# A change to a kernel

A Trainium2 kernel in Tile. Each change is traced through the code before it is run; then its result is given, and at the end why.

## The inputs

From the reference program:

~~~python
D_MODEL = 1024
BATCH = 1
SEQ = 256
DEPTH = 1
CHUNK = 64
Q_BLOCK = 128
SSD_INNER = D_MODEL // 2
SSD_HEAD_DIM = 64
SSD_HEADS = SSD_INNER // SSD_HEAD_DIM
SSD_GROUPS = 2
SSD_STATE = 128
SSD_CONV = 4
SSD_BC = SSD_GROUPS * SSD_STATE
XBC_DIM = SSD_INNER + 2 * SSD_BC
MLA_V = 64
MLA_HEADS = (D_MODEL - SSD_INNER) // MLA_V
MLA_NOPE = 64
MLA_ROPE = 32
Q_LORA = 384
KV_LORA = 256
ROPE_BASE = 10000.0
MIX_WIDTH = SSD_INNER + MLA_HEADS * MLA_V
OFF_Z = 0
OFF_XBC = OFF_Z + SSD_INNER
OFF_DT = OFF_XBC + XBC_DIM
OFF_QA = OFF_DT + SSD_HEADS
OFF_KVA = OFF_QA + Q_LORA
OFF_KR = OFF_KVA + KV_LORA
IN_COLS = OFF_KR + MLA_ROPE
N_EXPERTS = 32
TOP_K = 4
D_FF_EXPERT = 1024
SWIGLU_LIMIT = 7.0
SWIGLU_ALPHA = 1.702
MOE_BLOCK = 256
NORM_EPS = 1e-6
MAX_STREAM_OFFSET = 16384
kernel_name = 'hybrid_ssd_mla_moe_stream_block'
~~~

The reference program's inputs, by name, type and shape:

~~~text
x: float32 [1, 256, 1024]
c: float32 [1, 1024]
positions: int32 [1, 256]
w_ada: float32 [1, 1024, 6144]
b_ada: float32 [1, 6144]
pre_mix_norm: float32 [1, 1024]
w_in: float32 [1, 1024, 2216]
conv_w: float32 [1, 4, 1024]
conv_b: float32 [1, 1024]
dt_bias: float32 [1, 8]
a_log: float32 [1, 8]
d_skip: float32 [1, 8]
ssd_norm: float32 [1, 512]
q_a_norm: float32 [1, 384]
w_q_up: float32 [1, 384, 768]
kv_a_norm: float32 [1, 256]
w_kv_up: float32 [1, 256, 1024]
mla_norm: float32 [1, 512]
w_out: float32 [1, 1024, 1024]
post_mix_norm: float32 [1, 1024]
pre_ffn_norm: float32 [1, 1024]
w_router: float32 [1, 1024, 32]
b_router: float32 [1, 32]
w_gate_up: float32 [1, 32, 1024, 2048]
b_gate_up: float32 [1, 32, 2048]
w_down: float32 [1, 32, 1024, 1024]
b_down: float32 [1, 32, 1024]
post_ffn_norm: float32 [1, 1024]
~~~

## The kernel

This version passes the check below. Parts that the changes do not touch are left out, as marked.

~~~python
import math
from contextlib import ExitStack
import numpy as np
import concourse.bass as bass
import concourse.tile as tile
from concourse import mybir
F32 = mybir.dt.float32
F32R = mybir.dt.float32r
BF = mybir.dt.bfloat16
I32 = mybir.dt.int32
U32 = mybir.dt.uint32
AF = mybir.ActivationFunctionType
OP = mybir.AluOpType
AX = mybir.AxisListType
PSUM = bass.MemoryType.PSUM
D = 1024
S = 256
P = 128
TT = S // P
KT = D // P
# ... lines 21 to 23 left out
FF = 1024
FT = FF // P
CAP = 64
OV = 32
EPS = 1e-6
# ... lines 29 to 37 left out
def constants():
    c = np.zeros((P, IDW + CEND), np.float32)
    i = np.arange(P)
    same = (i[:, None] // CHUNK) == (i[None, :] // CHUNK)
# ... lines 42 to 48 left out
    c[:, CIO : CIO + CAP] = 1.0 + np.arange(CAP)[None, :]
# ... lines 50 to 56 left out
RING = 7
PAIRS = (("w0", "w1"), ("w2", "w3"), ("w4", "w5"), ("w6", "x0"), ("f2", "f3"), ("f4", "f5"), ("f0", "f6"), ("f7", "f8"), ("v1", "v3"))
HALF = {t: (i, j) for i, p in enumerate(PAIRS) for j, t in enumerate(p)}
class Stream:
    def __init__(self, alloc, tags):
        self.alloc, self.free, self.todo, self.held = alloc, list(tags), [], {}
        self.idle, self.pairs, self.want_small = {"x0"}, [], 0
    def want(self, name, load, pair=False):
        self.want_small += not pair
        self.todo.append((name, load, pair))
# ... lines 67 to 95 left out
    def done(self, name):
        self.add(self.held.pop(name)[1])
    def add(self, *tags):
        for t in tags:
            if isinstance(t, int):
                self.pairs.append(t)
            elif self.want_small and t[0] == "w":
# ... lines 103 to 106 left out
def body(ctx, tc, a, out, ne=NE):
    nc = tc.nc
    V, A, G, T, SP = nc.vector, nc.scalar, nc.gpsimd, nc.tensor, nc.sync
    sb = ctx.enter_context(tc.tile_pool(name="sb", bufs=1))
    whole = {}
    def tl(shape, name, tag=None, dt=F32):
        tag = tag or name
        if tag not in HALF:
            return sb.tile(shape, dt, tag=tag, name=name)
        i, j = HALF[tag]
        if i not in whole:
            whole[i] = pair(i, "".join(PAIRS[i]))
        return part_of(whole[i], j, shape)
# ... lines 120 to 129 left out
        return sb.tile([P, 4096], F32, tag=f"pair{tag}", name=name) if isinstance(tag, int) else tl([P, 2048], name, tag)
    idf = tl([P, IDW], "ident")
    A.dma_start(idf, a["cst"][:, 0:IDW])
    ident, freq = idf[:, :P], idf[:, P:]
    early = tl([E_END, P], "early")
    SP.dma_start(early[E_C : E_C + 8, :], a["c"].rearrange("b (k q) -> (b k) q", q=P))
    SP.dma_start(early[E_PM : E_PM + 8, :], a["pre_mix_norm"].rearrange("l (k q) -> (l k) q", q=P))
    SP.dma_start(early[E_B1 : E_B1 + 16, :], a["b_ada"][:, 0:2048].rearrange("l (k q) -> (l k) q", q=P))
# ... lines 138 to 140 left out
    x = tl([P, TT, D], "x")
    for t in range(TT):
        SP.dma_start(x[:, t, :], a["x"].rearrange("b (t p) d -> p (b t) d", p=P)[:, t, :])
# ... lines 144 to 151 left out
    wr = v2[:, 1792:2048].rearrange("p (k e) -> p k e", k=KT)
    bgr = tl([P, 4, P], "bgr")
    g1b = tl([P, D], "g1b")
    small = []
    def side(dst, src):
        small.append((dst, src))
    def rows(r, src, n):
        side(prm[r : r + n, :], src.rearrange("l (k q) -> (l k) q", q=P))
# ... lines 160 to 162 left out
    for r, src, n in ((0, a["b_ada"][:, 3072:5120], 8), (8, a["pre_ffn_norm"], 4)):
        side(prm2[r : r + n, :], src.rearrange("l (k q) -> (l k) q", q=2 * P))
# ... lines 165 to 168 left out
    for j, n in enumerate(("dt_bias", "a_log", "d_skip")):
        side(hd[:, j, :], a[n].to_broadcast([P, NH]))
    for j, o in enumerate((2048, 2560, 5120, 5632)):
        side(badd[32 * j : 32 * j + 1, :], a["b_ada"][:, o : o + 512])
    side(brt, a["b_router"].to_broadcast([P, NE]))
    side(wr.rearrange("p (j r) e -> p j (r e)", r=2), a["w_router"].rearrange("l (j p r) e -> p (l j) (r e)", p=P, r=2))
    side(bgr.rearrange("p r q -> p (r q)"), a["b_gate_up"].rearrange("l e (m q) -> (l e m) q", q=4 * P))
    side(g1b, a["post_mix_norm"].to_broadcast([P, D]))
    st_ = Stream(buffer, [f"w{j}" for j in range(RING)])
# ... lines 178 to 183 left out
    w_gu = a["w_gate_up"].rearrange("l e (j p r) c -> (l e) p j (r c)", p=P, r=2)
    w_dn = a["w_down"].rearrange("l e (j p r) c -> (l e) p j r c", p=P, r=4)
    def ld(view, src):
        def f(t):
            SP.dma_start(view(t), src)
        return f
    def want_mod(h, ks):
        for k0 in ks:
            def f(t, k0=k0):
                tv = t.rearrange("p (k s c) -> p k s c", k=2, s=2)
                for s in range(2):
                    SP.dma_start(tv[:, :, s, :], w_adh[:, k0 : k0 + 2, s, h, :])
            st_.want(f"mod{h}{k0}", f)
# ... lines 197 to 204 left out
    def ld_nat(k0):
        def f(t):
            tv = natv(t)
            SP.dma_start(tv[:, :, 0:392], w_in[:, k0 : k0 + 2, 1536:1928])
            SP.dma_start(tv[:, :, 392:424], w_in[:, k0 : k0 + 2, 2184:2216])
            SP.dma_start(tv[:, :, 424:680], w_in[:, k0 : k0 + 2, 1928:2184])
        return f
    def some(n):
        for _ in range(min(n, len(small))):
            dst, src = small.pop(0)
            def f(dst=dst, src=src):
                tc.keep_in_program_order(SP.dma_start(dst, src))
            st_.side(f)
    want_mod(0, (0, 2, 4, 6))
    for q in range(4):
        st_.want(f"xbc{2 * q}", ld(halves, w_in[:, 2 * q : 2 * q + 2, 512:1536]))
        if q < 2:
            want_mod(1, (4 * q,))
        st_.want(f"nat{2 * q}", ld_nat(2 * q))
        if q < 2:
            want_mod(1, (4 * q + 2,))
    some(8)
    for k0 in range(0, KT, 4):
        st_.want(f"z{k0}", ld(zv, w_in[:, k0 : k0 + 4, 0:512]))
    wq1 = v3[:, 0:768]
    side(wq1, w_q[:, 2, :])
    small.insert(0, small.pop())
    st_.want("wq0", ld(qv, w_q[:, 0:2, :]))
    some(4)
    st_.want("wkv", ld(halves, w_kv))
    some(2)
    def want_wo(*ks):
        for k0 in ks:
            st_.want(f"wo{k0}", ld(halves, w_out[:, k0 : k0 + 2, :]))
    for r in (1, 2):
        want_wo(*{2: (4, 6)}.get(r, ()))
        for k in range(KT):
            st_.want(f"ada{r}{k}", ld(lambda t: t, w_ada[:, k, 2048 * r : 2048 * r + 2048]))
            some(1)
# ... lines 244 to 272 stand in the diff
    onesb = tl([P, P], "onesb", dt=BF)
    V.memset(onesb, 1.0)
    epsc = tl([P, 1], "epsc")
    V.memset(epsc, EPS)
    epsw = tl([P, 1], "epsw")
    halfpi = tl([P, 1], "halfpi")
    V.memset(halfpi, math.pi / 2)
    scr = tl([P, 512], "scr", dt=BF)
    prT = tl([P, P], "prT")
    biasT = tl([P, 4 * P], "biasT")
    gate = tl([P, TT, NE], "gate")
    rkp = tl([P, TT, NE], "rkp")
    cnt = tl([1, NE], "cnt", dt=I32)
    md2 = tl([P, 2, KT], "md2")
    def d_of(q):
        return slice(256 * (q // 2) + q % 2, 256 * (q // 2) + 256, 2)
    def col(r):
        return prT[:, r : r + 1]
    def rstd_of(ss, n, width, name, r=None):
        m = tl([P, n], name + "m")
        A.activation(m, ss, AF.Sqrt, bias=epsc, scale=1.0 / width)
# ... lines 294 to 297 left out
    with ExitStack() as fc:
        ps = fc.enter_context(tc.tile_pool(name="ps", bufs=1, space=PSUM))
        turn = {}
        def bank(name, tag="A"):
            return ps.tile([P, 512], F32, tag=tag, name=name, bufs={"A": 4, "B": 2, "Z": 2}[tag])
        def two(shape, name):
            turn[name] = 1 - turn.get(name, 1)
            return tl(shape, name, f"{name}{turn[name]}")
        flip = [0]
        def evac(dst, src, eng=None):
# ... lines 308 to 310 left out
            if eng == "v":
                V.tensor_copy(dst, src)
            else:
                A.copy(dst, src)
        def transpose_rows(src, nk, evac_fn, tag, first=0):
            for k0 in range(first, nk, 2):
                b = bank("tr", tag)
                bv = b.rearrange("p (k t q) -> p k t q", k=2, t=TT)
                n = min(2, nk - k0)
                for k in range(n):
                    for t in range(TT):
                        T.transpose(bv[:, k, t, :], src[:, t, (k0 + k) * P : (k0 + k + 1) * P], ident)
                evac_fn(k0, n, b)
        pt = bank("pt", "B")
        T.transpose(pt[:, :E_END], early, ident[:E_END, :E_END])
        prE = tl([P, E_END], "prE")
        V.tensor_copy(prE, pt[:, :E_END])
        cact = tl([P, KT], "cact")
        A.activation(cact, prE[:, E_C : E_C + KT], AF.Silu)
        crep = v2[:, 1536:1792].rearrange("p (k e) -> p k e", k=KT)
        V.tensor_copy(crep, cact[:, :, None].to_broadcast([P, KT, 32]))
# ... lines 332 to 339 left out
        V.tensor_scalar(kk, kk, MAGIC, None, op0=OP.subtract)
        rest = 2 * math.pi
        for j, bits in enumerate((7, 9, 11, 24)):
            if j < 3:
                q = 2.0 ** (math.floor(math.log2(rest)) - bits + 1)
                cj = math.floor(rest / q) * q
            else:
                cj = float(np.float32(rest))
            rest -= cj
            V.scalar_tensor_tensor(ang, kk, -cj, ang, op0=OP.mult, op1=OP.add)
        V.tensor_scalar(ang, ang, 0.5, None, op0=OP.mult)
# ... lines 351 to 354 left out
        A.activation(ch_, ang, AF.Sin, bias=halfpi, scale=-1.0)
        cos = tl([P, TT, 16], "cos")
        sin = tl([P, TT, 16], "sin")
        V.scalar_tensor_tensor(sin, sh_, 2.0, ch_, op0=OP.mult, op1=OP.mult)
        V.scalar_tensor_tensor(cos, sh_, -2.0, sh_, op0=OP.mult, op1=OP.mult)
        V.tensor_scalar(cos, cos, 1.0, None, op0=OP.add)
        ssx = tl([P, TT], "ssx")
        xn = tl([P, TT, D], "xn", "f0")
        for t in range(TT):
            A.activation(xn[:, t, :], x[:, t, :], AF.Square, accum_out=ssx[:, t : t + 1])
        rx = rstd_of(ssx, TT, D, "rx")
        for t in range(TT):
            A.activation(xn[:, t, :], x[:, t, :], AF.Copy, scale=rx[:, t : t + 1])
        hT = tl([P, KT, S], "hT", "f1")
        hThl = pair(4, "hThl", F32R)
        hTh, hTl = (part_of(hThl, j, [P, KT, S]) for j in range(2))
        transpose_rows(xn, KT, lambda k0, n, b: evac(hT[:, k0 : k0 + n, :].rearrange("p k s -> p (k s)"), b[:, : n * S], "a"), "A")
        def split(w, i, n=2048, eng=V, parts=1, heng=A, own=None):
# ... lines 373 to 375 left out
            for i in range(parts):
                sl = slice(i * n // parts, (i + 1) * n // parts)
                if heng is A:
                    A.copy(hi[:, sl], w[:, sl])
                else:
                    tc.keep_in_program_order(heng.tensor_copy(hi[:, sl], w[:, sl]))
                eng.tensor_tensor(lo[:, sl], w[:, sl], hi[:, sl], op=OP.subtract)
# ... lines 383 to 387 left out
        a1 = tl([P, KT], "a1")
# ... lines 389 to 396 left out
        def mod_sum(h):
            b = bank("mo", "Z")
            for k0 in range(0, KT, 2):
                w = st_.take(f"mod{h}{k0}").rearrange("p (k s c) -> p k s c", k=2, s=2)
                for k in range(2):
                    for s in range(2):
                        o = 64 * k + 32 * s
                        T.matmul(b[o : o + 32, :], crep[:, k0 + k, :], w[:, k, s, :], start=k0 == 0, stop=k0 == KT - 2)
                st_.done(f"mod{h}{k0}")
            sums[h] = two([P, 512], "md")
            A.copy(sums[h], b)
        def mod_use(h):
            for j in range(4):
                T.matmul(mc[:, 8 * h + 2 * j : 8 * h + 2 * j + 2], sums[h][:, j * P : (j + 1) * P], sel, start=h + j == 0, stop=True,
                         skip_group_check=True)
            half = two([P, 2, 4], "mh")
            ksl = slice(4 * h, 4 * h + 4)
# ... lines 414 to 416 left out
            for j in range(4):
                k = 4 * h + j
                A.activation(hTh[:, k, :], hT[:, k, :], AF.Identity, bias=half[:, 0, j : j + 1], scale=a1[:, k : k + 1])
# ... lines 420 to 423 left out
        def split_xbc(q):
            w = [halves(v) for v in split(st_.take(f"xbc{2 * q}"), 5 + q % 2, parts=2)]
            st_.done(f"xbc{2 * q}")
            return w
        def in_xbc(q, w):
            k0 = 2 * q
            for k in (0, 1):
                for ct in range(8):
                    mm3(pa[ct // 2][:, ct % 2, :], [v[:, k, ct * P : (ct + 1) * P] for v in w], (hTh[:, k0 + k, :], hTl[:, k0 + k, :]),
                        k0 + k == 0 and ct % 2 == 0, k0 + k == KT - 1, skip_group_check=True)
        def split_nat(q):
            w = [natv(v) for v in split(st_.take(f"nat{2 * q}"), 7, 1360, eng=G)]
            st_.done(f"nat{2 * q}")
            return w
        def in_nat(q, w):
            k0 = 2 * q
            for k in (0, 1):
                for t in range(TT):
                    h = [v[:, k0 + k, t * P : (t + 1) * P] for v in (hTh, hTl)]
                    mm3(pn[t][:, :424], h, [v[:, k, 0:424] for v in w], k0 + k == 0 and t == 1, k0 + k == KT - 1, skip_group_check=True)
                    mm3(pn[2][:, t * 256 : t * 256 + 256], h, [v[:, k, 424:680] for v in w], k0 + k + t == 0, k0 + k == KT - 1,
                        skip_group_check=True)
# ... lines 446 to 462 left out
        T.transpose(pt[:, :R_END], prm[:R_END, :], ident[:R_END, :R_END])
        for r in range(2):
            T.transpose(pt[:, R_END + 12 * r : R_END + 12 * r + 12], prm2[:, r::2], ident[:12, :12])
# ... lines 466 to 470 left out
        for t in range(TT):
            V.tensor_copy(qkn[:, t, :QL], pn[t][:, 8 : 8 + QL])
            A.copy(qkn[:, t, QL:], pn[2][:, t * 256 : t * 256 + 256])
        ssq = tl([P, 2 * TT], "ssq")
        dtk = tl([P, TT, 40], "dtk")
        for t in range(TT):
            A.activation(scr[:, :QL], qkn[:, t, :QL], AF.Square, accum_out=ssq[:, t : t + 1])
            A.activation(scr[:, :KVL], qkn[:, t, QL:], AF.Square, accum_out=ssq[:, TT + t : TT + t + 1])
            V.tensor_copy(dtk[:, t, 0:8], pn[t][:, 0:8])
            V.tensor_copy(dtk[:, t, 8:40], pn[t][:, 392:424])
        ordered = tc.manual_schedule(engines={mybir.EngineType.PE})
        ordered.__enter__()
        qkT = part_of(qk, 1, [P, 5, S])
        def ev_gain(k0, n, b):
            for k in range(n):
                r = R_QA + k0 + k
                A.activation(qkT[:, k0 + k, :], b[:, k * S : (k + 1) * S], AF.Copy, scale=col(r))
# ... lines 488 to 490 left out
        def gate_in(k0):
            zc = zv(st_.take(f"z{k0 - k0 % 4}"))[:, k0 % 4 : k0 % 4 + 2, :]
# ... lines 493 to 495 left out
            A.copy(zt[:, 0], zc)
            G.tensor_tensor(zt[:, 1], zc, zt[:, 0], op=OP.subtract)
            if k0 % 4 == 2:
                st_.done(f"z{k0 - 2}")
            for k in range(2):
                for t in range(TT):
                    mm3(pz[t], [v[:, k0 + k, t * P : (t + 1) * P] for v in (hTh, hTl)], [zt[:, j, k, :] for j in range(2)], k0 + k == 0, k0 + k == KT - 1)
            if k0 == KT - 2:
# ... lines 504 to 506 left out
        def rope(dst, src, t, n, cos, sin):
            cb = cos[:, t, None, :].to_broadcast([P, n, 16])
            sb_ = sin[:, t, None, :].to_broadcast([P, n, 16])
            ts_ = [two([P, 4, 16], f"ro{m}_")[:, :n, :] for m in range(1, 5)]
# ... lines 511 to 516 left out
        def q_up(t, h):
# ... lines 518 to 522 left out
            bv = b[:, :384].rearrange("p (h c) -> p h c", h=4)
# ... lines 524 to 528 left out
        def kv_up(t, h):
# ... lines 530 to 533 left out
            bv = b.rearrange("p (h c) -> p h c", h=4)
# ... lines 535 to 539 left out
        ms = []
# ... lines 541 to 543 left out
        def weighed(k):
            w = st_.take(f"ada1{k}")
            for h in range(2):
                sl = slice(1024 * h, 1024 * h + 1024)
# ... lines 548 to 555 left out
        def ada(n=1):
            for _ in range(min(n, len(rows_left))):
# ... lines 558 to 560 left out
                done = (r, k) in ((1, 0), (2, KT - 1))
# ... lines 562 to 647 left out
        def qk_tr(h0):
            for src, dst in ((qn, qT), (kn, kT)):
                b = bank("qkt")
                bv = b.rearrange("p (h t q) -> p h t q", h=2, t=TT)
# ... lines 652 to 657 left out
        on = onx[:, 0:1024].rearrange("p (t c) -> p t c", t=TT)
# ... lines 659 to 661 left out
        at, prs = [], {}
        def score(i):
# ... lines 664 to 666 left out
            bv = b.rearrange("p (h k) -> p h k", h=per)
# ... lines 668 to 672 left out
            pr = two([P, 512], "pr")
            for h in range(per):
                A.activation(pr[:, h * kl : (h + 1) * kl], bv[:, h, :], AF.Exp, bias=mx[:, h : h + 1], scale=SCALE,
                             accum_out=den[:, t, h0 + h : h0 + h + 1])
            prs[i] = pr
        def turn_p(i):
            pr, tb = prs[i], at[3]
# ... lines 680 to 721 left out
        bn = tl([P, TT, 256], "bn")
# ... lines 723 to 725 left out
        def xc_tr(ct):
            b = bank("xt", "B")
            bv = b.rearrange("p (t c q) -> p t c q", t=TT, c=2)
# ... lines 729 to 740 left out
        def cb():
            b = bank("cb", "B")
            for t in range(TT):
                for g in range(2):
                    ts_ = slice(t * P, (t + 1) * P)
# ... lines 746 to 748 left out
        def state(c):
# ... lines 750 to 755 left out
            bv = heads(b)
# ... lines 757 to 777 left out
        def decay(t, h0):
            md = (two([P, 512], "md") if t == 0 else onx[:, 1024 + 128 * h0 : 1536 + 128 * h0]).rearrange("p (h l) -> p h l", h=4)
            b = bank("rr", "B")
            bv = b.rearrange("p (h l) -> p h l", h=4)
# ... lines 782 to 800 left out
        def ev_mix(off, r):
            def f(k0, n, b):
                for k in range(n):
                    h, bk = mixh[:, off + k0 + k, :], b[:, k * S : (k + 1) * S]
                    A.activation(h, bk, AF.Copy, scale=col(r + k0 + k))
# ... lines 806 to 808 left out
        def part(k, i, own=None):
            wo[k] = [halves(v) for v in split(st_.take(f"wo{k}"), i, parts=4, eng=G, heng=G if k >= 4 else A, own=own)]
            st_.done(f"wo{k}")
        def proj(t, h, ks):
            for k in ks:
                mm3(pm[2 * t + h], [v[:, k, t * P : (t + 1) * P] for v in (mixh, mixl)],
                    [v[:, k % 2, h * 512 : h * 512 + 512] for v in wo[k - k % 2]], k == 4, k == 3)
        tiles = [(t, h) for t in range(TT) for h in range(2)]
        def spread(dst, r, j):
            for h in range(2):
                b = bank("bc", "Z")
                T.matmul(b, ones[32 * (j + h) : 32 * (j + h) + 1, :], ms[r][32 * (j + h) : 32 * (j + h) + 1, :], start=True, stop=True)
                V.tensor_tensor(dst[:, h * 512 : h * 512 + 512], b, dst[:, h * 512 : h * 512 + 512], op=OP.mult)
        s2, a2 = md2[:, 0, :], md2[:, 1, :]
        wra = tl([P, KT, NE], "wra")
        def columns():
            b2 = prT[:, R_B2 : R_B2 + 16].rearrange("p (r h q) -> p r h q", r=2, h=2)
            for r in range(2):
                b = bank("mt2", "Z")
                for q in range(4):
                    T.transpose(b[:, q * P : (q + 1) * P], ms[r][:, d_of(q)], ident)
                bv = b.rearrange("p (q j m) -> p j q m", q=4, j=4)[:, 2 - 2 * r : 4 - 2 * r, :, 0]
                V.tensor_tensor(md2[:, r, :].rearrange("p (h q) -> p h q", h=2), bv, b2[:, r], op=OP.add)
            V.scalar_tensor_tensor(a2, a2, 1.0, prT[:, R_PF : R_PF + KT], op0=OP.add, op1=OP.mult)
            V.tensor_tensor(wra, wr, a2[:, :, None].to_broadcast([P, KT, NE]), op=OP.mult)
        def shift_logits():
            sw = tl([P, KT, NE], "sw", "prm")
            V.tensor_tensor(sw, wr, s2[:, :, None].to_broadcast([P, KT, NE]), op=OP.mult)
# ... lines 837 to 839 left out
            T.matmul(b[:, :NE], ones, sr, start=True, stop=True)
            V.tensor_tensor(brt, b[:, :NE], brt, op=OP.add)
        def bias_columns():
            pt = bank("pt", "B")
            bq = bgr.rearrange("p r q -> p (r q)")
            for r in range(4):
                T.transpose(pt[:, r * P : (r + 1) * P], bq[:, r::4], ident)
            evac(biasT.rearrange("p (n r) -> p r n", r=4), pt.rearrange("p (r n) -> p r n", r=4))
        def half_logits(src, h, tag, eng):
            b = bank("x2t", "B")
            for q in range(4):
                T.transpose(b[:, q * P : (q + 1) * P], src[:, h * 512 : h * 512 + 512][:, d_of(q)], ident)
# ... lines 852 to 857 left out
        def warm(n):
            b = bank("warm", "B")
            for _ in range(n):
                T.matmul(b, onesb, scr, start=True, stop=True)
# ... lines 862 to 936 left out
        part(0, 6, "f1")
# ... lines 938 to 948 left out
        spread(g1b, 0, 0)
# ... lines 950 to 955 left out
        st_.add(5)
# ... lines 957 to 966 left out
        def rstd2(ss, r):
            V.tensor_scalar(ss[:, 0:1], ss[:, 0:1], 1.0 / D, EPS, op0=OP.mult, op1=OP.add)
            A.activation(r, ss[:, 1:2], AF.Sqrt, bias=ss[:, 0:1], scale=1.0 / D)
            V.reciprocal(r, r)
        def mixed(t, h):
            sl = slice(h * 512, h * 512 + 512)
            A.activation(scr, pm[2 * t + h], AF.Square, accum_out=ssm[:, t, h : h + 1])
            V.tensor_tensor(pgs[t][:, sl], pm[2 * t + h], g1b[:, sl], op=OP.mult)
        def residual(t):
            rm = tl([P, 1], f"rm{t}")
            rstd2(ssm[:, t, :], rm)
            for h in range(2):
                sl = slice(h * 512, h * 512 + 512)
                V.scalar_tensor_tensor(x[:, t, sl], pgs[t][:, sl], rm, x[:, t, sl], op0=OP.mult, op1=OP.add)
                A.activation(scr, x[:, t, sl], AF.Square, accum_out=ss2[:, t, h : h + 1])
# ... lines 982 to 984 left out
        def chosen(t):
# ... lines 986 to 988 left out
            V.tensor_tensor(eq[:, t], cst[:, CE : CE + NE, None].to_broadcast([P, NE, 4]), ixf[:, t, None, :].to_broadcast([P, NE, 4]), op=OP.is_equal)
            with nc.allow_low_precision(reason="zeros and ones"):
# ... lines 991 to 1003 left out
        st_.add(4, 6, 7)
# ... lines 1005 to 1011 left out
        use = [half_logits(x[:, 1, :], h, f"pr{h}", "va"[h]) for h in range(2)]
# ... lines 1013 to 1015 left out
        st_.add(8)
        logits(1)
        chosen(1)
        warm(6)
        rank(1)
        pc_ = bank("ct")
        for t in range(TT):
            T.matmul(pc_[0:1, 0:NE], onesb[:, 0:1], mskb[:, t, :], start=t == 0, stop=t == TT - 1)
        tc.keep_in_program_order(V.tensor_copy(cnt, pc_[0:1, 0:NE]))
    mp = ctx.enter_context(tc.tile_pool(name="mp", bufs=1, space=PSUM))
    acc = tl([P, TT, D], "acc", "f1")
    iota = cst[:, CIO : CIO + CAP]
    def gather(e):
        oh = tl([P, TT, CAP], "oh", f"oh{e % 2}")
        for t in range(TT):
            V.tensor_scalar(oh[:, t, :], iota, rkp[:, t, e : e + 1], r2[:, t : t + 1], op0=OP.is_equal, op1=OP.mult)
        pg = mp.tile([P, 512], F32, tag="sm", name="pg")
        for t in range(TT):
            for h in range(2):
                T.matmul(pg[64 * h : 64 * h + 64, :], oh[:, t, :], x[:, t, h * 512 : h * 512 + 512], start=t == 0, stop=t == TT - 1)
# ... lines 1036 to 1056 stand in the diff
        A.copy(gs[0], gu[0])
        copy(gs[1], gu[1])
# ... lines 1059 to 1089 stand in the diff
        for f in range(FT):
            for g in range(2):
                ch = g ^ swap
                T.matmul(py[64 * g : 64 * g + 64, :], ac[:, f, :], wd(f, ch),
                         start=f == 0, stop=f == FT - 1)
        return py
    def keep_down(e, py):
        if e % 2 == 0:
            comb[0] = tl([P, 512], "cm0", "pv2")
            comb[1] = tl([P, 512], "cm1", "bn")
        A.copy(comb[e & 1][0:64, :], py[0:64, :])
        V.tensor_copy(comb[(e & 1) ^ 1][64:128, :], py[64:128, :])
    def spread_cols(es):
        go = tl([P, TT, 4, CAP], "go", "pt0")
        for t in range(TT):
            for j, ee in enumerate(es):
                V.tensor_scalar(go[:, t, j, :], iota, rkp[:, t, ee : ee + 1], gate[:, t, ee : ee + 1], op0=OP.is_equal, op1=OP.mult)
        return go
    def spread_mats(go, tag="bgr"):
        pg = mp.tile([P, 2, TT, P], F32, tag="sm", name="pgt")
        for ch in range(2):
            for t in range(TT):
                T.transpose(pg[:, ch, t, :], go[:, t, 2 * ch : 2 * ch + 2, :].rearrange("p j s -> p (j s)"), ident)
        gt = tl([P, 2, TT, P], "gtm", tag)
        A.copy(gt, pg)
        return gt
    bias_left = [(t, ch) for t in range(TT) for ch in range(2)]
    def scatter(lhs, rhs, bias=None, tag="pc", chs=(0, 1), ts=range(TT)):
        for t in ts:
            for ch in chs:
                pc = mp.tile([P, 512], F32, tag=tag, name="pc", bufs=2)
                if bias is not None and (t, ch) == bias_left[0]:
                    T.matmul(pc, bias[:, t, :], end[0:NE, D + ch * 512 : D + ch * 512 + 512], start=True, stop=False)
                T.matmul(pc, lhs(t, ch), rhs(ch), start=bias is None or (t, ch) != bias_left[0], stop=True)
                V.tensor_tensor(acc[:, t, ch * 512 : ch * 512 + 512], acc[:, t, ch * 512 : ch * 512 + 512], pc, op=OP.add)
    def warm(n):
        b = mp.tile([P, 512], F32, tag="tp", name="warm", bufs=2)
        for _ in range(n):
            T.matmul(b, onesb, scr, start=True, stop=True)
    ovs = tl([P, 4, 2, OV], "ovs")
    def ov_up(e, rk, wg, tag):
        ovt = tl([P, TT, 2, P], "ovt", tag)
        io = iota[:, :OV]
        oh = tl([P, TT, OV], "oho")
        go = tl([P, TT, 5, OV], "goo", "md1")
# ... lines 1135 to 1137 left out
        pg = mp.tile([P, 256], F32, tag="sm", name="pgo")
        for t in range(TT):
            for j in range(4):
                T.matmul(pg[OV * j : OV * j + OV, :], oh[:, t, :], x[:, t, j * 256 : j * 256 + 256], start=t == 0, stop=t == TT - 1)
        xg = tl([P, 256], "xgo", "pt1")
        A.copy(xg, pg)
        G.memset(go, 0.0)
        for t in range(TT):
            for j in (0, 2, 4):
                V.tensor_scalar(go[:, t, j, :], io, rk[:, t : t + 1], gate[:, t, e : e + 1], op0=OP.is_equal, op1=OP.mult)
        warm(5)
        pg = mp.tile([P, 2, 4, OV], F32, tag="sm", name="pgp")
        for c in range(2):
            T.transpose(pg[:, c].rearrange("p j s -> p (j s)"), xg[:, c::2], ident)
        xT = tl([P, KT, OV], "xTo", "pv0")
        V.tensor_tensor(xT.rearrange("p (j c) s -> p c j s", c=2), pg, a2.rearrange("p (j c) -> p c j", c=2)[:, :, :, None].to_broadcast([P, 2, 4, OV]), op=OP.mult)
        V.tensor_tensor(xT, xT, s2[:, :, None].to_broadcast([P, KT, OV]), op=OP.add)
        pg = mp.tile([P, TT, 2, P], F32, tag="sm", name="pgq")
        for t in range(TT):
            for ch in range(2):
                T.transpose(pg[:, t, ch, :], go[:, t, ch : ch + 4].rearrange("p j s -> p (j s)"), ident)
        A.copy(ovt, pg)
# ... lines 1160 to 1166 stand in the diff
        tp = mp.tile([P, 4, 2, 2, OV], F32, tag="sm", name="tpo")
        for c in range(4):
            T.transpose(tp[:, c].rearrange("p g h s -> p (g h s)"), gs[:, rows_of(c)], ident)
        warm(8)
        u = tl([P, 4, 2, 2, OV], "uo", "pv0")
        for g in range(2):
            bv = biasT[:, e * 16 + 8 * g : e * 16 + 8 * g + 8].rearrange("p (h c) -> p c h", h=2)
            V.tensor_tensor(u[:, :, g], tp[:, :, g], bv[:, :, :, None].to_broadcast([P, 4, 2, OV]), op=OP.add)
        V.tensor_scalar(u, u, 7.0, None, op0=OP.min)
        A.activation(ovs, u[:, :, 0], AF.Sigmoid, scale=1.702)
        V.tensor_scalar(u[:, :, 1], u[:, :, 1], -7.0, 1.0, op0=OP.max, op1=OP.add)
        V.tensor_tensor(ovs, ovs, u[:, :, 0], op=OP.mult)
        V.tensor_tensor(ovs, ovs, u[:, :, 1], op=OP.mult)
        return ovt
    def ov_down(wd, ovt):
        py = mp.tile([P, 512], F32, tag="py", name="pyo")
        for i in range(4):
            for z in range(2):
                f = 2 * i + z
                for ch in range(2):
                    o = 64 * z + 32 * ch
                    T.matmul(py[o : o + OV, :], ovs[:, f % 4, f // 4, :], wd(f, ch), start=i == 0, stop=i == 3)
        yo = tl([P, 512], "yo", "md1")
        A.copy(yo, py)
        scatter(lambda t, ch: ovt[:, t, ch, :], lambda ch: yo)
    def overflow(e, wg, wd, tag):
        n = nc.values_load(cnt[0:1, e : e + 1], min_val=0, max_val=S)
        with tc.If(n > CAP, label=f"more{e}"):
            rk = tl([P, TT], "rk")
            first = CAP + OV * (e % 2)
            def blocks():
                V.tensor_scalar(rk, rkp[:, :, e], float(first), None, op0=OP.subtract)
                with tc.For_i(0, (n - first + OV - 1) // OV, 1):
                    ov_down(wd, ov_up(e, rk, wg, tag))
                    V.tensor_scalar(rk, rk, float(OV), None, op0=OP.subtract)
            if first == CAP:
                blocks()
            else:
                with tc.If(n > first):
                    blocks()
                V.tensor_scalar(rk, rkp[:, :, e], float(CAP), None, op0=OP.subtract)
                ov_down(wd, ov_up(e, rk, wg, tag))
    def gates_by_expert():
        pg = mp.tile([P, TT, P], F32, tag="sm", name="pgb")
        for t in range(TT):
            T.transpose(pg[:NE, t, :], gate[:, t, :], ident)
        gT = tl([NE, TT, P], "gT", "prm")
        A.copy(gT, pg[:NE])
        return gT
    def gain():
# ... lines 1217 to 1224 stand in the diff
    xT = gathered(0, gather(0))
    e4 = tl([P, TT, 4], "e4")
    tc.keep_in_program_order(V.tensor_tensor(e4, m8[:, :, 0:4], m8[:, :, 0:1].to_broadcast([P, TT, 4]), op=OP.subtract))
    A.activation(e4, e4, AF.Exp)
    d4 = tl([P, TT], "d4")
    V.tensor_reduce(d4, e4, axis=AX.X, op=OP.add)
    V.reciprocal(d4, d4)
    V.tensor_tensor(e4, e4, d4[:, :, None].to_broadcast([P, TT, 4]), op=OP.mult)
    for t in range(TT):
        V.tensor_tensor(eq[:, t], eq[:, t], e4[:, t, None, :].to_broadcast([P, NE, 4]), op=OP.mult)
# ... lines 1235 to 1246 stand in the diff
            st_.done(f"dn{e}_{j}")
    bias = None
    last = ne - 1
# ... lines 1250 to 1262 stand in the diff
        if ahead:
            overflow(e, wg, wd, f"pr{(e + ahead) % 2}")
# ... lines 1265 to 1271 stand in the diff
            xTn = gathered(e + 1, xg)
        if e % 2 == 0 and e < last - 1:
            go = spread_cols((e, e + 1, e + 1, e))
# ... lines 1275 to 1282 stand in the diff
            st_.done(f"gu{e}_{j}")
        if e == 9:
            end = late[0]
            bias = gates_by_expert()
        pair = e > 0 and e % 2 == 0
        if pair and e < last - 1:
            scatter(lambda t, ch: gt[:, ch, t, :], lambda ch: comb[ch], bias)
# ... lines 1290 to 1354 stand in the diff
        if (t, h) == (1, 0):
            A.activation(acc[:, t, sl], acc[:, t, sl], AF.Copy, scale=rf)
# ... lines 1357 to 1366 stand in the diff
    normed(1, 0)
    normed(1, 1)
    for t, h in ((0, 0), (0, 1), (1, 1), (1, 0)):
        sl = slice(h * 512, h * 512 + 512)
        SP.dma_start(out[0, t * P : (t + 1) * P, sl], x[:, t, sl])
    ordered.__exit__(None, None, None)
_INS = ["x", "c", "positions", "w_ada", "b_ada", "pre_mix_norm", "w_in", "conv_w", "conv_b", "dt_bias", "a_log", "d_skip",
        "ssd_norm", "q_a_norm", "w_q_up", "kv_a_norm", "w_kv_up", "mla_norm", "w_out", "post_mix_norm", "pre_ffn_norm",
        "w_router", "b_router", "w_gate_up", "b_gate_up", "w_down", "b_down", "post_ffn_norm"]
def kernel(**inputs):
    import concourse.bacc as bacc
    from concourse.bass_utils import run_bass_kernel_spmd
    nc = bacc.Bacc("TRN2", target_bir_lowering=False, num_devices=1, dynamic_dma_scratch_size=256)
    arrays = {f"in_{n}": np.ascontiguousarray(inputs[n]) for n in _INS}
    arrays["in_cst"] = constants()
    aps = {n[3:]: nc.dram_tensor(n, v.shape, mybir.dt.from_np(v.dtype), kind="ExternalInput").ap() for n, v in arrays.items()}
    out = nc.dram_tensor("out_0", (1, S, D), F32, kind="ExternalOutput").ap()
    with tile.TileContext(nc, schedule_with_timeline_sim=True) as tc, ExitStack() as ctx:
        body(ctx, tc, aps, out)
    r = run_bass_kernel_spmd(nc, [arrays], core_ids=[0])
    return r.results[0]["out_0"]
~~~

## The check

Each version is built for the chip and then run in the instruction-level simulator with its race detector on. The run must end, and the outputs must be finite and agree with the reference within bounds. A version can fail by a data race, a semaphore race, a deadlock, NaN or inf, wrong values, a read of memory that it has not written, or a refusal by the build. The simulator fills memory that was never written with NaN and refuses most reads of bytes that still belong to an earlier tile. Tile gives a tile its slot at its first write; tiles of one tag take their slots in the order in which the code first writes them, while other ready work may be reordered; a deadlock over slots is found when the kernel is built.

## Change 1, to the kernel above

~~~diff
--- before.py
+++ after.py
@@ -244,29 +244,23 @@
     want_wo(0, 2)
     late = []
     def ld_end(t):
-        SP.dma_start(t[:, 0:D], a["post_ffn_norm"].to_broadcast([P, D]))
+        for h in range(2):
+            SP.dma_start(t[64 + 32 * h : 65 + 32 * h, D : D + 512], a["post_ffn_norm"][:, 512 * h : 512 * h + 512])
         SP.dma_start(t[0:NE, D : 2 * D], a["b_down"].rearrange("l e d -> (l e) d"))
-    def ld_last(ch):
+    w_guh = a["w_gate_up"].rearrange("l e (j p r) (g h c) -> (l e) p j (r g) h c", p=P, r=2, g=2, h=2)
+    def ld_half(e, h, i):
         def f(t):
-            def go(j, r0, n, c0, w):
-                SP.dma_start(halfv(t)[:, 4 * j + r0 : 4 * j + r0 + n, c0 : c0 + w], w_dn[ne - 1][:, j, r0 : r0 + n, 512 * ch + c0 : 512 * ch + c0 + w])
-            for c0, w in ((0, 256), (256, 256)) if ch else ((0, 512),):
-                go(0, 0, 4, c0, w)
-                if c0 == 0:
-                    go(1, 0, 4, c0, w)
-                else:
-                    go(1, 0, 2, c0, w)
-                    go(1, 2, 2, c0, w)
+            tv = t.rearrange("p (j m c) -> p j m c", j=2, m=4)
+            for j in range(2):
+                SP.dma_start(tv[:, j], w_guh[e][:, 2 * i + j, :, h, :])
         return f
-    def halfv(t):
-        return t.rearrange("p (f c) -> p f c", f=FT)
     for e in range(ne):
         if e == 8:
             st_.side(lambda: late.append(tl([P, 2 * D], "end", "v2")) or ld_end(late[0]))
         for j in range(KT // 2):
-            st_.want(f"gu{e}_{j}", ld(lambda t: t, w_gu[e][:, j]), True)
+            st_.want(f"gu{e}_{j}", ld(lambda t: t, w_gu[e][:, j]) if e < ne - 1 else ld_half(e, j // 2, j % 2), True)
         for j in range(2):
-            st_.want(f"dn{e}_{j}", ld(lambda t: t, w_dn[e][:, j].rearrange("p r c -> p (r c)")) if e < ne - 1 else ld_last(j), True)
+            st_.want(f"dn{e}_{j}", ld(lambda t: t, w_dn[e][:, j].rearrange("p r c -> p (r c)")), True)
     st_.pump()
     ones = tl([P, P], "ones")
     V.memset(ones, 1.0)
@@ -1036,21 +1030,21 @@
         xg = tl([P, 512], "xg", "pt1")
         A.copy(xg, pg)
         return xg
-    def gathered(e, xg):
+    def gathered(e, xg, tag=None):
         pg = mp.tile([P, 4, 2, CAP], F32, tag="sm", name="pgt")
         for q in range(4):
             T.transpose(pg[:, q].rearrange("p h s -> p (h s)"), xg[:, d_of(q)], ident)
-        xT = tl([P, KT, CAP], "xT", f"pr{e % 2}")
+        xT = tl([P, KT, CAP], "xT", tag or f"pr{e % 2}")
         V.tensor_tensor(xT.rearrange("p (h q) s -> p q h s", h=2), pg, a2.rearrange("p (h q) -> p q h", h=2)[:, :, :, None].to_broadcast([P, 4, 2, CAP]), op=OP.mult)
         V.tensor_tensor(xT, xT, s2[:, :, None].to_broadcast([P, KT, CAP]), op=OP.add)
         return xT
     def halves_of_up():
         return [mp.tile([P, 512], F32, tag="gu", name="gu", bufs=2) for _ in range(2)]
-    def up(gu, xT, ws, ks):
+    def up(gu, xT, ws, ks, hs=range(2)):
         for k in ks:
-            for h in range(2):
+            for h in hs:
                 for g in range(2):
-                    T.matmul(gu[h][64 * g : 64 * g + 64, :], xT[:, k, :], ws(k)[:, g * 1024 + h * 512 : g * 1024 + h * 512 + 512],
+                    T.matmul(gu[h][64 * g : 64 * g + 64, :], xT[:, k, :], ws(k, 2 * g + h),
                              start=k == 0, stop=k == KT - 1)
     def up_out(gu, tag, copy=V.tensor_copy):
         gs = [tl([P, 512], f"gs{h}", (tag, "md0")[h]) for h in range(2)]
@@ -1059,31 +1053,33 @@
         return gs
     def rows_of(c):
         return slice(c, 512, 4)
-    def act(e, gs, parts=1):
-        tp = [mp.tile([P, 4, 2, CAP], F32, tag="tp", name="tp", bufs=2) for _ in range(2)]
-        u = tl([P, FT, 2, CAP], "u", "g1b")
-        sg = tl([P, FT, CAP], "sg", "pv0")
-        ac = tl([P, FT, CAP], "ac", "pv1")
-        bv = biasT[:, e * 16 : e * 16 + 16].rearrange("p (g f) -> p f g", g=2)
-        for f in range(FT):
-            T.transpose(tp[f // 4][:, f % 4].rearrange("p g s -> p (g s)"), gs[f // 4][:, rows_of(f % 4)], ident)
-        n = FT // parts
-        def biased(i):
-            fs = slice(i * n, i * n + n)
-            for h in range(i * n // 4, (i + 1) * n // 4):
-                hs = slice(4 * h, 4 * h + 4)
-                V.tensor_tensor(u[:, hs], tp[h], bv[:, hs, :, None].to_broadcast([P, 4, 2, CAP]), op=OP.add)
-        biased(0)
-        for i in range(parts):
-            fs = slice(i * n, i * n + n)
+    def act(e, gs):
+        return Act(e).turn(gs, range(2)).biased(range(2)).rest(0, FT).ac
+    class Act:
+        def __init__(self, e):
+            self.tp = [mp.tile([P, 4, 2, CAP], F32, tag="tp", name="tp", bufs=2) for _ in range(2)]
+            self.u = tl([P, FT, 2, CAP], "u", "g1b")
+            self.sg = tl([P, FT, CAP], "sg", "pv0")
+            self.ac = tl([P, FT, CAP], "ac", "pv1")
+            self.bv = biasT[:, e * 16 : e * 16 + 16].rearrange("p (g f) -> p f g", g=2)
+        def turn(self, gs, hs):
+            for f in range(4 * hs[0], 4 * hs[-1] + 4):
+                T.transpose(self.tp[f // 4][:, f % 4].rearrange("p g s -> p (g s)"), gs[f // 4][:, rows_of(f % 4)], ident)
+            return self
+        def biased(self, hs):
+            for h in hs:
+                fs = slice(4 * h, 4 * h + 4)
+                V.tensor_tensor(self.u[:, fs], self.tp[h], self.bv[:, fs, :, None].to_broadcast([P, 4, 2, CAP]), op=OP.add)
+            return self
+        def rest(self, f0, f1):
+            fs = slice(f0, f1)
+            u, sg = self.u, self.sg
             V.tensor_scalar(u[:, fs], u[:, fs], 7.0, None, op0=OP.min)
             A.activation(sg[:, fs], u[:, fs, 0, :], AF.Sigmoid, scale=1.702)
             V.tensor_scalar(u[:, fs, 1, :], u[:, fs, 1, :], -7.0, 1.0, op0=OP.max, op1=OP.add)
             V.tensor_tensor(sg[:, fs], sg[:, fs], u[:, fs, 0, :], op=OP.mult)
-            V.tensor_tensor(ac[:, fs], sg[:, fs], u[:, fs, 1, :], op=OP.mult)
-            if i + 1 < parts:
-                biased(i + 1)
-        return ac
+            V.tensor_tensor(self.ac[:, fs], sg[:, fs], u[:, fs, 1, :], op=OP.mult)
+            return self
     comb = [None, None]
     def down(e, ac, wd, swap):
         py = mp.tile([P, 512], F32, tag="py", name="py")
@@ -1160,7 +1156,7 @@
         gu = mp.tile([P, 512], F32, tag="py", name="guo")
         for k in range(KT):
             for j in range(4):
-                T.matmul(gu[OV * j : OV * j + OV, :], xT[:, k, :], wg(k)[:, j * 512 : j * 512 + 512], start=k == 0, stop=k == KT - 1)
+                T.matmul(gu[OV * j : OV * j + OV, :], xT[:, k, :], wg(k, j), start=k == 0, stop=k == KT - 1)
         gs = tl([P, 512], "gso", "md1")
         A.copy(gs, gu)
         warm(2)
@@ -1217,8 +1213,10 @@
         for h in range(2):
             sl = slice(h * 512, h * 512 + 512)
             b = mp.tile([P, 512], F32, tag="pc", name="bc", bufs=2)
-            T.matmul(b, ones[64 + 32 * h : 65 + 32 * h, :], ms[1][64 + 32 * h : 65 + 32 * h, :], start=True, stop=True)
-            V.tensor_tensor(end[:, sl], b, end[:, sl], op=OP.mult)
+            r = slice(64 + 32 * h, 65 + 32 * h)
+            V.tensor_tensor(ms[1][r, :], ms[1][r, :], end[r, D : D + 512], op=OP.mult)
+            T.matmul(b, ones[r, :], ms[1][r, :], start=True, stop=True)
+            A.copy(end[:, sl], b)
         return end[:, 0:D]
     G.memset(acc, 0.0)
     gs = wd = gt = None
@@ -1235,12 +1233,16 @@
     V.tensor_reduce(gate, eq, axis=AX.X, op=OP.add)
     def weights_down(e):
         ts_ = [st_.take(f"dn{e}_{j}") for j in range(2)]
-        if e < ne - 1:
-            return lambda f, ch: ts_[f // 4][:, f % 4 * D + ch * 512 : f % 4 * D + ch * 512 + 512]
-        return lambda f, ch: halfv(ts_[ch])[:, f, :]
+        return lambda f, ch: ts_[f // 4][:, f % 4 * D + ch * 512 : f % 4 * D + ch * 512 + 512]
     def weights_up(e):
         ts_ = [st_.take(f"gu{e}_{j}") for j in range(KT // 2)]
-        return lambda k: ts_[k // 2][:, k % 2 * 2 * FF : k % 2 * 2 * FF + 2 * FF]
+        def quarter(k, j):
+            if e < ne - 1:
+                o = k % 2 * 2 * FF + 512 * j
+                return ts_[k // 2][:, o : o + 512]
+            o = k % 4 * 1024 + j // 2 * 512
+            return ts_[j % 2 * 2 + k // 4][:, o : o + 512]
+        return quarter
     def finish_down(e, ac, wd):
         keep_down(e, down(e, ac, wd, e & 1))
         for j in range(2):
@@ -1250,13 +1252,9 @@
     for e in range(ne):
         wg = weights_up(e)
         wdp, wd = wd, weights_down(e)
-        ahead = e in (0, 2, 3, last)
-        if e == last - 1:
-            finish_down(e - 1, ac, wdp)
+        ahead = e in (0, 2, 3)
         if e == last:
-            py = down(e - 1, ac, wdp, 0)
-            ylp = tl([P, 512], "yl", "pv2")
-            A.copy(ylp, py)
+            break
         gu = halves_of_up()
         tc.mark_branch_hint_location(f"more{e}", engines=[mybir.EngineType.PE])
         up(gu, xT, wg, range(0, 2))
@@ -1265,7 +1263,7 @@
             st_.done(f"gu{e}_0")
         if e < last - 1:
             xg = gather(e + 1)
-        if 0 < e < last - 1:
+        if 0 < e < last:
             finish_down(e - 1, ac, wdp)
         up(gu, xT, wg, range(2, 4))
         if e < last - 1:
@@ -1275,8 +1273,9 @@
         if e == 19:
             g2b = gain()
         up(gu, xT, wg, range(4, 8))
-        xT = xTn if e < last - 1 else xTl
-        gs = up_out(gu, "g1b", A.copy if e == last else V.tensor_copy)
+        if e < last - 1:
+            xT = xTn
+        gs = up_out(gu, "g1b")
         if not ahead:
             overflow(e, wg, wd, f"pr{(e + ahead) % 2}")
         for j in range(1 if ahead else 0, KT // 2):
@@ -1290,65 +1289,91 @@
             if bias is not None:
                 bias_left.pop(0)
                 bias = bias if bias_left else None
-        ac = act(e, gs, 2 if e == last else 1)
+        ac = act(e, gs)
         if pair and e == last - 1:
             scatter(lambda t, ch: gt[:, ch, t, :], lambda ch: comb[ch])
-        if e == last - 1:
-            gt = gtl
-        elif e % 2 == 0:
+        if e % 2 == 0 and e < last - 1:
             gt = spread_mats(go)
-        if e == last - 2:
-            xTl = gathered(last, gather(last))
+        if e == last - 6:
+            xTl = gathered(last, gather(last), "xl")
             gtl = spread_mats(spread_cols((last - 1, last - 1, last, last)), "cbs")
+    gu = halves_of_up()
+    parts = ((0, 512), (512, 256), (768, 256))
+    fin = {}
+    def ylp_into(t, ch, tag):
+        fin[t, ch] = mp.tile([P, 512], F32, tag=tag, name="fin", bufs=2)
+        if ch:
+            T.matmul(fin[t, ch], ident, acc[:, t, 512:1024], start=True, stop=False, skip_group_check=True)
+        T.matmul(fin[t, ch], gtl[64 * ch : 64 * ch + 64, 0, t, :], ylp[64 * ch : 64 * ch + 64, :], start=not ch, stop=False, skip_group_check=ch == 1)
+    tc.mark_branch_hint_location(f"more{last}", engines=[mybir.EngineType.PE])
+    up(gu, xTl, wg, range(0, 4), (0,))
+    overflow(last, wg, wd, "pr0")
+    py = down(last - 1, ac, wdp, 0)
+    ylp = tl([P, 512], "yl", "pv2")
+    A.copy(ylp, py)
+    for j in range(2):
+        st_.done(f"dn{last - 1}_{j}")
+    up(gu, xTl, wg, range(4, 8), (0,))
+    act_ = Act(last)
+    gs = [tl([P, 512], f"gs{h}", ("bn", "md0")[h]) for h in range(2)]
+    A.copy(gs[0], gu[0])
+    up(gu, xTl, wg, range(0, 2), (1,))
+    act_.turn(gs, (0,)).biased((0,)).rest(0, 4)
+    up(gu, xTl, wg, range(2, 4), (1,))
+    for t in range(TT):
+        ylp_into(t, 0, "pc")
+    up(gu, xTl, wg, range(4, 8), (1,))
+    A.copy(gs[1], gu[1])
     tc.keep_in_program_order(A.activation(epsw, epsc, AF.Sqrt))
     ssf = tl([P, TT, 3], "ssf")
-    parts = ((0, 512), (512, 256), (768, 256))
-    def gained(t, i):
-        c0, w = parts[i]
-        src = fin[t, i][:, 0:w] if i == 2 else acc[:, t, c0 : c0 + w]
-        V.tensor_tensor(acc[:, t, c0 : c0 + w], src, g2b[:, c0 : c0 + w], op=OP.mult)
-    def last_scatter(t, i, now=True):
-        c0, w = parts[i]
-        fv = fin[t, i][:, 0:w]
-        T.matmul(fv, gt[:, 1, t, :], yl[i], start=False, stop=True)
-        if i < 2:
-            V.tensor_tensor(acc[:, t, c0 : c0 + w], acc[:, t, c0 : c0 + w], fv, op=OP.add)
-            fv = acc[:, t, c0 : c0 + w]
-        A.activation(scr[:, 0:w], fv, AF.Square, accum_out=ssf[:, t, i : i + 1])
-        if i == 0:
-            V.tensor_scalar(ssf[:, t, 0:1], ssf[:, t, 0:1], 1.0 / D, EPS, op0=OP.mult, op1=OP.add)
-        elif i == 1:
-            V.scalar_tensor_tensor(ssf[:, t, 1:2], ssf[:, t, 1:2], 1.0 / D, ssf[:, t, 0:1], op0=OP.mult, op1=OP.add)
-        else:
-            A.activation(ssf[:, t, 2:3], ssf[:, t, 2:3], AF.Sqrt, bias=ssf[:, t, 1:2], scale=1.0 / D)
-        if now:
-            gained(t, i)
-    fin = {}
-    for i, tag in ((0, "gu"), (1, "pc"), (2, "tp")):
-        c0, w = parts[i]
-        ch = c0 // 512
-        for t in range(TT):
-            fin[t, i] = mp.tile([P, 512], F32, tag=tag, name="fin", bufs=2)
-            fv = fin[t, i][:, 0:w]
-            if i == 2:
-                T.matmul(fv, ident, acc[:, t, c0 : c0 + w], start=True, stop=False)
-            T.matmul(fv, gt[64 * ch : 64 * ch + 64, 0, t, :], ylp[64 * ch : 64 * ch + 64, c0 % 512 : c0 % 512 + w], start=i < 2, stop=False)
     ordered.__exit__(None, None, None)
     ordered = tc.manual_schedule(engines={mybir.EngineType.PE, mybir.EngineType.Activation, mybir.EngineType.DVE})
     ordered.__enter__()
+    pyl = [mp.tile([P, 512], F32, tag=tag, name="pyl") for tag in ("py", "sm")]
+    def down_part(fs, ch, c0=0, w=512):
+        for f in fs:
+            g = f % 2
+            T.matmul(pyl[ch][64 * g : 64 * g + 64, c0 : c0 + w], act_.ac[:, f, :], wd(f, ch)[:, c0 : c0 + w], start=f < 2, stop=f >= 6,
+                     skip_group_check=True)
+    down_part(range(0, 4), 0)
+    act_.turn(gs, (1,)).biased((1,)).rest(4, 8)
+    down_part(range(0, 4), 1)
+    for t in range(TT):
+        ylp_into(t, 1, "gu")
+    down_part(range(4, 8), 0)
+    down_part(range(4, 8), 1, 0, 256)
+    down_part(range(4, 8), 1, 256, 256)
     yl = []
     for i, (c0, w) in enumerate(parts):
-        py = mp.tile([P, 512], F32, tag=("py", "sm", "py")[i], name="pyl")
-        for f0 in (0, 4):
-            for f in range(f0, f0 + 4):
-                g = f % 2
-                wv = wd(f, c0 // 512)[:, c0 % 512 : c0 % 512 + w]
-                T.matmul(py[64 * g : 64 * g + 64, 0:w], ac[:, f, :], wv, start=f < 2, stop=f >= 6)
         yl.append(tl([P, w], f"yl{i}", ("bn", "pt0", "md1")[i]))
-        A.copy(yl[i], py[:, 0:w])
-        if i:
-            for t in range(TT):
-                last_scatter(t, i - 1)
+        A.copy(yl[i], pyl[min(i, 1)][:, c0 % 512 : c0 % 512 + w])
+    def fin_of(t, i):
+        c0, w = parts[i]
+        return fin[t, min(i, 1)][:, c0 % 512 : c0 % 512 + w]
+    def gained(t, i):
+        c0, w = parts[i]
+        V.tensor_tensor(acc[:, t, c0 : c0 + w], fin_of(t, i) if i else acc[:, t, c0 : c0 + w], g2b[:, c0 : c0 + w], op=OP.mult)
+    def last_scatter(t, i):
+        T.matmul(fin_of(t, i), gtl[:, 1, t, :], yl[i], start=False, stop=True, skip_group_check=i > 0)
+    def squares(t, i):
+        c0, w = parts[i]
+        A.activation(scr[:, 0:w], fin_of(t, i) if i else acc[:, t, c0 : c0 + w], AF.Square, accum_out=ssf[:, t, i : i + 1])
+    def rooted(t):
+        V.tensor_scalar(ssf[:, t, 0:1], ssf[:, t, 0:1], 1.0 / D, EPS, op0=OP.mult, op1=OP.add)
+        V.scalar_tensor_tensor(ssf[:, t, 1:2], ssf[:, t, 1:2], 1.0 / D, ssf[:, t, 0:1], op0=OP.mult, op1=OP.add)
+    for i in range(3):
+        for t in range(TT):
+            last_scatter(t, i)
+    for t in range(TT):
+        V.tensor_tensor(acc[:, t, 0:512], acc[:, t, 0:512], fin[t, 0], op=OP.add)
+    for i in range(2):
+        for t in range(TT):
+            squares(t, i)
+    for i in range(2):
+        for t in range(TT):
+            gained(t, i)
+    for t in range(TT):
+        rooted(t)
     def normed(t, h):
         sl = slice(h * 512, h * 512 + 512)
         rf = ssf[:, t, 2:3]
@@ -1357,10 +1382,12 @@
             G.tensor_tensor(x[:, t, sl], x[:, t, sl], acc[:, t, sl], op=OP.add)
         else:
             V.scalar_tensor_tensor(x[:, t, sl], acc[:, t, sl], rf, x[:, t, sl], op0=OP.mult, op1=OP.add)
-    last_scatter(0, 2)
+    for t in range(TT):
+        squares(t, 2)
+        A.activation(ssf[:, t, 2:3], ssf[:, t, 2:3], AF.Sqrt, bias=ssf[:, t, 1:2], scale=1.0 / D)
+    gained(0, 2)
     V.reciprocal(ssf[:, 0, 2:3], ssf[:, 0, 2:3])
     normed(0, 0)
-    last_scatter(1, 2, False)
     V.reciprocal(ssf[:, 1, 2:3], ssf[:, 1, 2:3])
     normed(0, 1)
     gained(1, 2)
~~~

### Trace

1. The hunks, in order.
- `ld_end`: `post_ffn_norm` goes to `end` rows 64 and 96, columns 1024:1536.
- `ld_half` replaces `ld_last`: expert 31's `gu` tiles get a new layout, its `dn` tiles the common one.
- `gathered` takes a tag; `up` takes `hs` and calls `ws(k, 2 * g + h)`.
- `act` becomes class `Act` (tags `tp`, `g1b`, `pv0`, `pv1`).
- `ov_up` calls `wg(k, j)`.
- `gain` scales `ms[1]` rows and copies the broadcast into `end[:, 0:1024]`.
- `weights_down` and `quarter`: new indexing.
- Loop: breaks at e = 31, `finish_down(29)` moves, `xTl` (new tag `xl`) and `gtl` are made at e = 25.
- Tail: expert 31 by hand on PSUM tags `gu`, `py`, `pc`, `tp`, `sm`.

2. Does `quarter` match `ld_half`? Tile n has h = n // 2, i = n % 2, laid out as 2 × 4 × 512 = 4096, with m = 2r + g. Row block k = 2·jrow + r, quarter j = 2g + h.
- k=0, j=0: tile 0, offset 0, which is jrow 0, r 0, g 0, h 0.
- k=3, j=2: tile 0, offset 3584 = 2048 + 3·512, so jrow 1, r 1, g 1, h 0.
- k=7, j=3: tile 3 (h 1, i 1), offset 3584, jrow 3, r 1, g 1.
All three agree. The group `(r g)` has strides 2048 and 1024, so it merges, and each DMA moves 2 KiB runs. For e < 31 the offset `k % 2 * 2 * FF + 512 * j` equals the old `g * 1024 + h * 512`.

3. Is every byte of `end` written before it is read? `scatter` reads `end[0:NE, D + ...]`, rows 0:32, from the `b_down` DMA. `gain` reads `end[r, D : D + 512]` at rows 64 and 96, exactly the two new DMAs; they miss rows 0:32. Both SBUF inputs of the multiply use the same `r`, so they start in one quadrant. `A.copy(end[:, sl], b)` fills 0:512 and 512:1024 at e = 19, and `g2b` is first read in the tail. Scaling the row before the broadcast gives the same product. The lines that make `ms` are left out.

4. Loop by hand.
- e=0: no `finish_down`, `xT = xTn`, `gt` for experts 0 and 1.
- e=24: `go` on `pt0` is consumed by `spread_mats` at the trip's end.
- e=25: `xg` (`pt1`) of expert 26 has been consumed by `gathered`; `gather(31)` takes `oh1` and `pt1`, `spread_cols` takes `pt0`, `gtl` takes `cbs`. No printed line of the loop uses `cbs` or `xl` again.
- e=29: `xT` becomes expert 30's, on `pr0`.
- e=30: `finish_down(29)` fills the odd halves of `comb`, before the `scatter` after `act`, which uses the `gt` of e = 28.
- e=31: `wg`, `wd` taken, `wdp` is expert 30's, then `break`, ahead of the hint mark, so `more31` is marked once.
Held weights at e = 30 and 31 are 4 + 2 + 2 = 8 tiles, the count of any middle trip. `xl` adds 8·64·4 = 2048 bytes a partition; the total cannot be formed.

5. PSUM slots: `sm` 1, `gu` 2, `tp` 2, `py` 1, `pc` 2 make 8 banks, with no new tag. Can a slot wait close a cycle?
- The `If` uses `sm`, `py`, `pc`, `tp`; only `gu[0]` is open then.
- `py` of `down(30)` is freed by `A.copy(ylp, py)`; `pyl[0]` comes later.
- `fin[t, 0]` takes both `pc` slots after the last `scatter`.
- `fin[t, 1]` takes `gu` after both `A.copy(gs[h], gu[h])`.
- `pyl[1]` takes `sm`, last used inside the `If`.
Each release precedes the next first write in code order.

6. SBUF tags in the tail. `overflow` takes `pr0` after expert 30's `up`. `ylp` (`pv2`) and `gs[0]` (`bn`) follow the e = 30 `scatter` that reads `comb`. `u` on `g1b` no longer meets `gs[0]`, which matters since `u` lives through both halves. The new `ac` (`pv1`) is first written in `rest(0, 4)`, after `down(last - 1, ac, wdp, 0)` reads the old one. `yl0` takes `bn` after `turn(gs, (0,))`. `turn` with `(1,)` runs f = 4..7 on `gs[1]`, written just above.

7. Do the split groups in `pyl` lose sums? The Trainium skill, "PSUM — Partial Sum Buffer", states that a first matmul clears the bits of the whole bank on the quadrants it writes. In `down_part(range(0, 4), ch)`, f=0 starts partitions 0:64 and f=1 starts 64:128, both 512 wide. f=2, 3 add. f=4..7 have `start=f < 2` false, so the 0:256 and 256:512 pieces of `pyl[1]` add onto set bits. They read `ac[:, 4:8]` after `rest(4, 8)`. With the common `dn` layout, `wd(f, ch)` holds rows 512·(f//4) + 4p + f%4, matching `rows_of`.

8. `fin`. With swap 0, `ylp[0:64]` is ch 0 and `ylp[64:128]` is ch 1; `gtl[:, 0]` holds expert 30 in both halves. `fin[t, 0]` starts with the `ylp` matmul, gets `yl[0]`, and is added to `acc[:, t, 0:512]`. `fin[t, 1]` starts with `ident` × `acc[:, t, 512:1024]`, issued after the last `scatter` and the `If`, so that half of `acc` is complete. Then `ylp` adds over 512 columns, `yl[1]` on 0:256, `yl[2]` on 256:512. `gtl[:, 1]` contracts 128 rows and sums the even-f and odd-f halves. The same page warns of two row tiles of one tiling mode writing one bank. Each `fin` bank gets one 64-row matmul, the rest use 128 rows, and ch 0 and ch 1 sit in different banks.

9. Two engines on `fin[t, 1]`: `squares(t, 1)` and `squares(t, 2)` on ScalarE, `gained(t, 1)` and `gained(t, 2)` on VectorE. That page counts read against read as a collision. All four address one tile, and Tile serializes same-bank pairs of two engines within a tensor. Likewise `A.copy(yl[1], ...)` follows all `pyl[1]` matmuls. Every such edge points forward in code order, which the manual schedule keeps, so no cycle arises. Each VectorE op has one PSUM input.

10. Norm. `squares(t, 0)` reads `acc` after the add and before `gained(t, 0)` overwrites it. `rooted` gives ss0/D + EPS, then ss1/D plus that; the Sqrt adds ss2/D. `gained(0, 2)` precedes `normed(0, 1)`, and `gained(1, 2)` precedes `normed(1, 1)`. The moved `Sqrt` on `epsw` now comes before a Sigmoid, which costs a table load only.

11. No printed line leads to a fault. The open items are the 2048 bytes of `xl` against an SBUF total that cannot be formed, and the group check, which the `skip_group_check` flags on `pyl` and `fin[t, 1]` address. The riskiest new access is the piecewise accumulation into `fin[t, 1]`. It is closed by `T.matmul(fin[t, ch], ident, acc[:, t, 512:1024], start=True, ...)`, which writes all 512 columns on 128 partitions before any add. The version is expected to pass, with a refusal for space the likeliest alternative.

Verdict before the run: it passes the check (chance of passing: 76 in 100).

### Result

The version passed the check. It also gave the right result on a Trainium2 chip.

## Why change 1 passed

A near version deadlocked:

~~~text
DeadlockException: Deadlock detected!
Tile xTo_13668 (needed by I-13593, BassTileConditionalBlock from kernel.py::1190) is waiting for a slot of tag 'pv0' of pool 'sb' (bufs=1); all of that tag's slots are held by sg_13518.
If the tiles on a line above must be live at the same time, raise bufs= for their tag or give some of them another tag.
  line 1408, in kernel: with tile.TileContext(nc, schedule_with_timeline_sim=True) as tc, ExitStack() as ctx:
~~~

From that version to this one (the hunks that bear on the fault; 3 others are left out):

~~~diff
--- before.py
+++ after.py
@@ -1305,18 +1304,21 @@
         fin[t, ch] = mp.tile([P, 512], F32, tag=tag, name="fin", bufs=2)
         if ch:
-            T.matmul(fin[t, ch], ident, acc[:, t, 512:1024], start=True, stop=False)
-        T.matmul(fin[t, ch], gtl[64 * ch : 64 * ch + 64, 0, t, :], ylp[64 * ch : 64 * ch + 64, :], start=not ch, stop=False)
+            T.matmul(fin[t, ch], ident, acc[:, t, 512:1024], start=True, stop=False, skip_group_check=True)
+        T.matmul(fin[t, ch], gtl[64 * ch : 64 * ch + 64, 0, t, :], ylp[64 * ch : 64 * ch + 64, :], start=not ch, stop=False, skip_group_check=ch == 1)
     tc.mark_branch_hint_location(f"more{last}", engines=[mybir.EngineType.PE])
     up(gu, xTl, wg, range(0, 4), (0,))
+    overflow(last, wg, wd, "pr0")
     py = down(last - 1, ac, wdp, 0)
     ylp = tl([P, 512], "yl", "pv2")
     A.copy(ylp, py)
+    for j in range(2):
+        st_.done(f"dn{last - 1}_{j}")
     up(gu, xTl, wg, range(4, 8), (0,))
-    gs = [tl([P, 512], f"gs{h}", ("g1b", "md0")[h]) for h in range(2)]
+    act_ = Act(last)
+    gs = [tl([P, 512], f"gs{h}", ("bn", "md0")[h]) for h in range(2)]
     A.copy(gs[0], gu[0])
     up(gu, xTl, wg, range(0, 2), (1,))
     act_.turn(gs, (0,)).biased((0,)).rest(0, 4)
     up(gu, xTl, wg, range(2, 4), (1,))
-    overflow(last, wg, wd, "pr0")
     for t in range(TT):
         ylp_into(t, 0, "pc")
~~~

The most fragile place is where `overflow(last, wg, wd, "pr0")` stands in the tail. Its `ov_up` makes `xTo` and `uo` on tag `pv0`, which has one slot, and `Act` puts `sg` on the same tag.

The near version called `overflow` after `act_.turn(gs, (0,)).biased((0,)).rest(0, 4)`. There `sg` is already written and stays live until `rest(4, 8)`, which comes after the conditional block. The message names the pair: `xTo_13668`, needed by `I-13593`, waits for `pv0`, held by `sg_13518`. The build found it, so no program existed.

The rule comes from the message: tiles of one tag with `bufs=1` cannot be live together. The passing version calls `overflow` right after `up(gu, xTl, wg, range(0, 4), (0,))`. Expert 30's `sg` had its last read in `act(e, gs)`, and the new `sg` is first written after the block. The kernel before the change was protected the same way: `overflow` always preceded `act`.

The same hunk moves `gs[0]` from `g1b` to `bn`. `u` takes `g1b` only after `turn(gs, (0,))` has read `gs[0]`, so that sharing was likely harmless (not run alone). Moving `act_ = Act(last)` decides nothing, since a slot is given at the first write.

The trace in hindsight. One clause of step 6 does not hold. It says that keeping `gs[0]` off `g1b` matters because `u` lives through both halves, but `gs[0]` has its last read in `turn(gs, (0,))`, before `biased((0,))` first writes `u`, so the two are never live together. The other steps stand. Step 5 came closest to the deciding line: it placed the `If` where only `gu[0]` is open, which holds for PSUM. Step 6 checked only `pr0` for `overflow` and never set `xTo` and `uo` against `sg` on `pv0`, the pair that deadlocked the near version. Step 11 therefore named `fin[t, 1]` as the riskiest access instead.

Step 3 rested on the left-out lines that make `ms`, step 4 on the use of `cbs` in left-out lines, and step 11 on a guess about `skip_group_check`. The passing check settles both open doubts: the 2048 bytes of `xl` fit, and the group check did not refuse. The chip run gave the right result with the split sums of steps 7 and 8.

To carry over. When a stage is split into halves or a `tc.If` block is moved, list every tag that the block allocates, SBUF as well as PSUM. For each single-slot tag, check that no tile is written before the block and still used after it.
